# A change to a kernel

A Trainium2 kernel in Tile. Each change is traced through the code before it is run; then its result is given, and at the end why.

## The inputs

From the reference program:

~~~python
D_MODEL = 1024
BATCH = 1
SEQ = 1024
DEPTH = 4
CTX_LEN = 256
GRID_W = 64
N_MIXERS = 3
WIDTH = D_MODEL
POOL_WINDOWS = (2, 4, 8, 16)
N_POOL_GROUPS = 4
POOL_GROUP = WIDTH // N_POOL_GROUPS
HEAD_DIM = 64
N_HEADS = WIDTH // HEAD_DIM
WIN_ROWS_MAX = 8
WIN_COLS = 16
CONV_WIDTH = 3
EPS = 1e-6
N_POOL_LAYERS = (DEPTH + 2) // 3
N_NA_LAYERS = (DEPTH + 1) // 3
N_CONV_LAYERS = DEPTH // 3
kernel_name = "hybrid_pool_natten_shortconv_dit"
_drawn_inputs = setup_inputs
def setup_inputs(seed: int = 0) -> dict:
    key = jax.random.key(seed)
    ks = jax.random.split(key, 20)
    nrm = jax.random.normal
    d, w = D_MODEL, WIDTH
    return {
        "x": nrm(ks[0], (BATCH, SEQ, d), jnp.float32),
        "c": nrm(ks[1], (BATCH, d), jnp.float32),
        "ctx": nrm(ks[2], (BATCH, CTX_LEN, d), jnp.float32),
        "c_ctx": nrm(ks[3], (d,), jnp.float32),
        "norm_g": 1.0 + 0.02 * nrm(ks[4], (DEPTH, d), jnp.float32),
        "ada_w": 0.5 * d ** -0.5 * nrm(ks[5], (DEPTH, d, 3 * d), jnp.float32),
        "ada_b": 0.01 * nrm(ks[6], (DEPTH, 3 * d), jnp.float32),
        "pool_w_in": d ** -0.5 * nrm(ks[7], (N_POOL_LAYERS, d, 2 * w), jnp.float32),
        "pool_w_grp": POOL_GROUP ** -0.5 * nrm(ks[8], (N_POOL_LAYERS, N_POOL_GROUPS, POOL_GROUP, POOL_GROUP), jnp.float32),
        "pool_scale": 1.0 + 0.1 * nrm(ks[9], (N_POOL_LAYERS, w), jnp.float32),
        "pool_w_out": w ** -0.5 * nrm(ks[10], (N_POOL_LAYERS, w, d), jnp.float32),
        "na_w_in": d ** -0.5 * nrm(ks[11], (N_NA_LAYERS, d, 4 * w), jnp.float32),
        "na_rpb": 0.1 * nrm(ks[12], (N_NA_LAYERS, N_HEADS, 2 * WIN_ROWS_MAX - 1, 2 * WIN_COLS - 1), jnp.float32),
        "na_w_out": w ** -0.5 * nrm(ks[13], (N_NA_LAYERS, w, d), jnp.float32),
        "conv_w_in": d ** -0.5 * nrm(ks[14], (N_CONV_LAYERS, d, 4 * w), jnp.float32),
        "conv_dw": CONV_WIDTH ** -0.5 * nrm(ks[15], (N_CONV_LAYERS, CONV_WIDTH, w), jnp.float32),
        "conv_db": 0.01 * nrm(ks[16], (N_CONV_LAYERS, w), jnp.float32),
        "conv_w_out": w ** -0.5 * nrm(ks[17], (N_CONV_LAYERS, w, d), jnp.float32),
        "final_g": 1.0 + 0.02 * nrm(ks[18], (d,), jnp.float32),
    }
def setup_inputs(seed=0):
    import zlib
    import numpy as np
    out = dict(_drawn_inputs(seed))
    spreads = {}
    factors = {'ctx': 2.981,
     'norm_g': 4.291,
     'ada_b': 3.778,
     'na_rpb': 8.0,
     'conv_db': 64.0,
     'final_g': 8.147}
    for name, (base, spread) in spreads.items():
        noise = np.random.default_rng([zlib.crc32(name.encode()), seed]).standard_normal(out[name].shape)
        drawn = base * np.exp(spread * noise) if base else spread * noise
        out[name] = __import__('jax').numpy.asarray(drawn.astype(out[name].dtype))
    for name, factor in factors.items():
        out[name] = (out[name] * factor).astype(out[name].dtype)
    return out
~~~

## The kernel

This version passes the check below. Parts that the changes do not touch are left out, as marked.

~~~python
import itertools
import numpy as np
import concourse.bacc as bacc
import concourse.bass as bass
import concourse.tile as tile
from concourse import mybir
from concourse.bass_utils import run_bass_kernel_spmd
F32 = mybir.dt.float32
F32R = mybir.dt.float32r
BF16 = mybir.dt.bfloat16
I32 = mybir.dt.int32
AF = mybir.ActivationFunctionType
ALU = mybir.AluOpType
E = mybir.EngineType
P = 128
D = 1024
KT = D // P
SEQ = 1024
CTX = 256
HALF = 512
ROWS = 16
GW = 64
HEADS = 16
HD = 64
CB = 8
NB = GW // CB
DEPTH = 4
EPS = 1e-6
NEG = -1e30
MROWS = ROWS + 3 * CB
V_NG, V_AB, V_PS, V_CW, V_CB, V_FG = 0, 32, 128, 144, 168, 176
V_ALL = 184
class Tiles(list):
    def __init__(self):
        self.pairs = []
class Net:
    def __init__(self, tc, ins, out):
        self.tc, self.nc, self.i, self.out = tc, tc.nc, ins, out
        self.n = 0
    def nm(self, s):
        self.n += 1
        return f"{s}_{self.n}"
    def slot(self, shape, dt=F32):
        return self.pa.tile(shape, dt, tag="a", name=self.nm("a"))
    def small(self, shape, dt=F32, tag="sm", bufs=4):
        return self.pc.tile(shape, dt, tag=tag, name=self.nm(tag), bufs=bufs)
    SPAN = {0: (0, HALF), 1: (HALF, HALF), "a": (HALF, CTX), "b": (HALF + CTX, CTX), "c": (0, CTX)}
    def bank(self, shape=(P, HALF)):
        return self.pp.tile(list(shape), F32, tag="mm", name=self.nm("mm"), bufs=self.banks)
    def split(self, hi, lo, src, lo_engine=None):
        self.nc.scalar.activation(hi, src, AF.Copy)
        (lo_engine or self.nc.vector).tensor_tensor(lo, src, hi.bitcast(F32), op=ALU.subtract)
    def weight(self, src, c0=0, c1=1024, own=False, raw=None, lo_engine=None):
        nc = self.nc
        if raw is None:
            raw = self.pw.tile([P, 1024], F32, tag="raw", name=self.nm("raw"), bufs=3)
            nc.sync.dma_start(raw[:, c0:c1], src[:, c0:c1])
        if own:
            hi, lo = self.slot([P, 1024], F32R), self.slot([P, 1024], F32R)
        else:
            hi = self.pw.tile([P, 1024], F32R, tag="whi", name=self.nm("whi"))
            lo = self.pw.tile([P, 1024], F32R, tag="wlo", name=self.nm("wlo"))
        self.split(hi[:, c0:c1], lo[:, c0:c1], raw[:, c0:c1], lo_engine)
        self.background()
        return hi, lo
    def mm3(self, ps, w, h, ks, begin=True, end=True):
        t = self.nc.tensor
        ks = list(ks)
        for k in ks:
            wh, wl = w(k)
            hh, hl = h(k)
            t.matmul(ps, wh, hh, start=(begin and k == ks[0]), stop=False)
            t.matmul(ps, wh, hl, start=False, stop=False)
            t.matmul(ps, wl, hh, start=False, stop=(end and k == ks[-1]))
    def ahead(self, fetch, args):
        got = []
        for a in args:
            got.append(fetch(*a))
            if len(got) > 1:
                yield got.pop(0)
        yield got.pop(0)
    def wk(self, W):
        if callable(W):
            return W
        return lambda k: (W[0][:, k * P:(k + 1) * P], W[1][:, k * P:(k + 1) * P])
    def gemm(self, W, h, ch, ks=range(KT)):
        if ch not in h:
            self.flush()
        ps = self.bank()[:, :self.SPAN[ch][1]]
        self.mm3(ps, self.wk(W), lambda k: h[ch][k], ks)
        self.tick()
        return ps
    def later(self, delay, fn):
        self.hooks.append([delay, fn])
    def tick(self):
        if self.hooks:
            self.hooks[0][0] -= 1
            while self.hooks and self.hooks[0][0] <= 0:
                self.hooks.pop(0)[1]()
    def flush(self):
        while self.hooks:
            self.hooks.pop(0)[1]()
    def ada_tile(self, l, conds, j, raw=None):
        nc = self.nc
        if raw is None:
            raw = self.pw.tile([P, 1024], F32, tag="raw", name=self.nm("raw"), bufs=3)
            nc.sync.dma_start(raw[:], self.i["ada"][l, j])
        for c in conds:
            junk = self.small([P, 1024], BF16, tag="junk", bufs=1)
            b = V_AB + 24 * l + j
            nc.vector.tensor_tensor_reduce(
                out=junk[:], in0=raw[:], in1=self.sil[c][:], scale=1.0, scalar=self.vec[:, b:b + 1],
                op0=ALU.mult, op1=ALU.add, accum_out=self.AB[l, c][1][:, j:j + 1])
    def gain(self, l, c, k0=0, k1=KT):
        A, m = self.AB[l, c]
        g = V_NG + 8 * l
        self.nc.vector.scalar_tensor_tensor(A[:, k0:k1], m[:, KT + k0:KT + k1], 1.0, self.vec[:, g + k0:g + k1],
                                            op0=ALU.add, op1=ALU.mult)
    def ada_all(self, l, x_parts, c_parts=()):
        for part in (1, 0, 2):
            conds = [c for c, ps in (("x", x_parts), ("c", c_parts)) if part in ps]
            if not conds:
                continue
            for k in range(KT):
                self.ada_tile(l, conds, part * KT + k)
                yield
            if part == 1:
                for c in conds:
                    self.gain(l, c)
        yield
    def background(self, n=None):
        for _ in range(self.bg_rate if n is None else n):
            while self.bg:
                try:
                    next(self.bg[0])
                    break
                except StopIteration:
                    self.bg.pop(0)
    def finish_background(self):
        while self.bg:
            self.background(1)
    def gate(self, l, c="x"):
        return self.AB[l, c][1][:, 2 * KT:3 * KT]
    def sumsq_start(self, n):
        acc, sq = self.slot([P, 2, HALF]), self.slot([P, 2, HALF])
        return [acc[:, 0, :n], acc[:, 1, :n], sq[:, 0, :n], sq[:, 1, :n]], n
    def sumsq_add(self, st, x, k, engine=None, whole=True):
        acc, last, *sq = st[0]
        nc = self.nc
        if k in (0, KT - 1):
            nc.scalar.activation(last if k else acc, x, AF.Square)
        else:
            nc.scalar.activation(sq[k % 2], x, AF.Square)
            (engine or nc.gpsimd).tensor_tensor(acc, acc, sq[k % 2], op=ALU.add)
        if k == KT - 1:
            if whole:
                nc.vector.tensor_tensor(acc, acc, last, op=ALU.add)
            del st[0][1 if whole else 2:]
    def rstd_tokens(self, st):
        return self.rstd_chain(self.rstd_sums(st))
    def rstd_sums(self, st):
        parts, n = st
        ps = self.bank()
        for j in range(n // P):
            for s in parts:
                self.nc.tensor.matmul(ps[:, j:j + 1], s[:, j * P:(j + 1) * P], self.ones[:, 0:1],
                                      start=s is parts[0], stop=s is parts[-1])
        return ps, n
    def rstd_chain(self, sums):
        nc = self.nc
        ps, n = sums
        q = n // P
        v = self.small([P, 4], tag="nv", bufs=2)
        nc.vector.tensor_scalar(v[:, :q], ps[:, :q], 1.0 / D, EPS, op0=ALU.mult, op1=ALU.add)
        t = self.small([P, 4], I32, tag="nt", bufs=2)
        nc.vector.tensor_scalar(t[:, :q], v[:, :q].bitcast(I32), 1, None, op0=ALU.logical_shift_right)
        y = self.small([P, 4], tag="ny", bufs=4)
        nc.vector.tensor_scalar(y[:, :q].bitcast(I32), t[:, :q], -1.0, float(0x5F3759DF), op0=ALU.mult, op1=ALU.add)
        for _ in range(3):
            u = self.small([P, 4], tag="nu", bufs=2)
            nc.vector.tensor_tensor(u[:, :q], y[:, :q], y[:, :q], op=ALU.mult)
            nc.vector.scalar_tensor_tensor(u[:, :q], u[:, :q], -0.5, v[:, :q], op0=ALU.mult, op1=ALU.mult)
            y2 = self.small([P, 4], tag="ny", bufs=4)
            nc.vector.scalar_tensor_tensor(y2[:, :q], u[:, :q], 1.5, y[:, :q], op0=ALU.add, op1=ALU.mult)
            y = y2
        dg = self.slot([P, 4, P])
        for j in range(q):
            nc.vector.tensor_scalar(dg[:, j, :], self.ident[:], y[:, j:j + 1], None, op0=ALU.mult)
        return dg, n
    def rstd_spread(self, dg, n):
        bc = self.bank()
        for j in range(n // P):
            self.nc.tensor.matmul(bc[:, j * P:(j + 1) * P], self.ones[:], dg[:, j, :], start=True, stop=True)
        return bc[:, :n]
    def norm_later(self, xs, st, l, c, n, h, key, delays=(1, 2)):
        got = []
        self.later(delays[0], lambda: got.append(self.rstd_tokens(st)))
        def spread():
            got.append((self.rstd_spread(*got[0]), self.hparts(n)))
        def some(k0):
            rs, dst = got[1]
            for k in range(k0, k0 + 2):
                self.modulate_k(xs[k], rs, l, c, k, *dst[k], n, None, k % 2)
            if k0 + 2 == KT:
                h[key] = dst
        self.later(delays[1], lambda: (spread(), some(0)))
        for k in range(2, KT, 2):
            self.later(1, lambda k=k: some(k))
    def modulate_k(self, x, rs, l, c, k, hi, lo, n, pool=None, act=False):
        nc = self.nc
        A, m = self.AB[l, c]
        A, B = A[:, k:k + 1], m[:, k:k + 1]
        xh = self.pt.tile([P, HALF], F32, tag="t2", name=self.nm("xh"), bufs=3)[:, :n]
        nc.vector.tensor_tensor(xh, x, rs, op=ALU.mult)
        nc.scalar.activation(hi, xh, AF.Identity, bias=B, scale=A)
        if act:
            nc.scalar.activation(xh, xh, AF.Identity, bias=B, scale=A)
        else:
            nc.vector.tensor_scalar(xh, xh, A, B, op0=ALU.mult, op1=ALU.add)
        (nc.gpsimd if (k % 2 if pool is None else pool) else nc.vector).tensor_tensor(lo, xh, hi.bitcast(F32), op=ALU.subtract)
    def hparts(self, n=HALF):
        r = []
        if n == HALF:
            for k in range(KT):
                t = self.slot([P, 2, HALF], F32R)
                r.append((t[:, 0, :], t[:, 1, :]))
        else:
            for k in range(0, KT, 2):
                t = self.slot([P, 4, n], F32R)
                r += [(t[:, 0, :], t[:, 1, :]), (t[:, 2, :], t[:, 3, :])]
        return r
    def xtiles(self, n=HALF):
        r = Tiles()
        s = 1024 // n
        for k in range(0, KT, s):
            t = self.slot([P, s, n])
            r += [t[:, j, :] for j in range(s)]
            r.pairs += [t[:, j:j + 2, :] for j in range(0, s, 2)]
        return r
    def stats(self, xs, n, engine=None):
        st = self.sumsq_start(n)
        for k in range(KT):
            self.sumsq_add(st, xs[k], k, engine)
        return st
    def out_proj(self, wsrc, y, l, groups, xold, spill, order=range(KT), ks={}):
        nc = self.nc
        def fetch(group, k):
            use = ks.get((group[0], k), order)
            return self.weight(wsrc[k], P * min(use), P * max(use) + P)
        W = self.ahead(fetch, [(group, k) for group in groups for k in range(KT)])
        for group in groups:
            xn = {ch: self.xtiles(self.SPAN[ch][1]) for ch in group}
            st = {ch: self.sumsq_start(self.SPAN[ch][1]) for ch in group}
            for k in range(KT):
                Wk = next(W)
                for ch in group:
                    g = self.gate(l, "c" if ch == "c" else "x")
                    old = xold(ch, k)
                    ps = self.gemm(Wk, y, ch, ks.get((ch, k), order))
                    nc.vector.scalar_tensor_tensor(xn[ch][k], ps, g[:, k:k + 1], old, op0=ALU.mult, op1=ALU.add)
                    if spill is not None and ch != "c":
                        nc.sync.dma_start(spill[k, :, ch * HALF:(ch + 1) * HALF], xn[ch][k])
                    self.sumsq_add(st[ch], xn[ch][k], k, nc.vector if ch == "b" else None, ch != "b")
            for ch in group:
                yield ch, xn[ch], st[ch]
    def old_from(self, src):
        def f(ch, k):
            o, n = self.SPAN[ch]
            t = self.pt.tile([P, HALF], F32, tag="t2", name=self.nm("xo"), bufs=3)[:, :n]
            self.nc.sync.dma_start(t, self.i["ctxT"][k] if ch == "c" else src[k, :, o:o + n])
            return t
        return f
    POOL_ORDER = (6, 7, 4, 5, 2, 3, 0, 1)
    def pool_in(self, li, h, chunks, start=None):
        nc = self.nc
        win = self.i["pool_in"][li]
        y, yct, U, Uc, W = {}, {}, {}, {}, {}
        def put(t, ch, ps=None):
            kind, k = t
            if kind == "u" and k not in U:
                U[k] = self.pt.tile([P, 16 + SEQ + 16], F32, tag="U", name=self.nm("U"), bufs=3)
                nc.gpsimd.memset(U[k][:, 0:16], 0.0)
                nc.gpsimd.memset(U[k][:, 16 + SEQ:], 0.0)
            if kind == "g" and k not in y:
                sg = self.slot([P, 2, HALF])
                y[k] = {0: sg[:, 0, :], 1: sg[:, 1, :]}
                if "c" in chunks:
                    if k // 4 not in yct:
                        yct[k // 4] = self.slot([P, 4, CTX])
                    y[k]["c"] = yct[k // 4][:, k % 4, :]
            if kind == "u" and ch == "c":
                Uc[k] = self.pt.tile([P, 16 + CTX + 16], F32, tag="Uc", name=self.nm("Uc"), bufs=2)
                nc.gpsimd.memset(Uc[k][:, 0:16], 0.0)
                nc.gpsimd.memset(Uc[k][:, 16 + CTX:], 0.0)
            if ps is None:
                ps = self.gemm(W[t], h, ch)
            if kind == "g":
                nc.scalar.activation(y[k][ch], ps, AF.Silu)
            elif ch == "c":
                nc.scalar.activation(Uc[k][:, 16:16 + CTX], ps, AF.Copy)
            else:
                nc.scalar.activation(U[k][:, 16 + ch * HALF:16 + (ch + 1) * HALF], ps, AF.Copy)
        def weight(t, own=False):
            if t not in W:
                W[t] = self.weight(win[t[1] + (KT if t[0] == "g" else 0)], own=own)
        def mix(gi, ch, Wg):
            w = 2 << gi
# ... lines 308 to 318 left out
            for j, k in enumerate(ks):
# ... lines 320 to 323 left out
                while step < w:
                    length -= step
                    s = self.pt.tile([P, HALF + 16], F32, tag="S", name=self.nm("S"), bufs=4)
                    (nc.vector if j else nc.gpsimd).tensor_tensor(s[:, :length], prev[:, off:off + length],
                                            prev[:, off + step:off + step + length], op=ALU.add)
                    prev, off = s, 0
                    step *= 2
                e, m = 16 * gi, w // 2 - 1
                if ch in (0, "c"):
                    nc.vector.tensor_tensor(prev[:, 0:m + 1], prev[:, 0:m + 1], self.edge[:, e:e + m + 1], op=ALU.mult)
                if ch in (1, "c") and m:
                    nc.vector.tensor_tensor(prev[:, n - m:n], prev[:, n - m:n], self.edge[:, e + 8:e + 8 + m], op=ALU.mult)
                d = self.pt.tile([P, HALF], F32, tag="t2", name=self.nm("d"), bufs=3)[:, :n]
                nc.vector.scalar_tensor_tensor(d, prev[:, :n], 1.0 / w, u[:, 16 + t0:16 + t0 + n],
                                               op0=ALU.mult, op1=ALU.subtract)
                self.split(dp[j][0], dp[j][1], d)
            def products():
                for j, k in enumerate(ks):
                    ps = self.bank()[:, :n]
                    self.mm3(ps, lambda kk: tuple(x[:, (2 * j + kk) * P:(2 * j + kk + 1) * P] for x in Wg),
                             lambda kk: dp[kk], range(2))
                    nc.vector.scalar_tensor_tensor(y[k][ch], ps, self.vec[:, V_PS + 8 * li + k:V_PS + 8 * li + k + 1],
                                                   y[k][ch], op0=ALU.mult, op1=ALU.mult)
            return products
        tiles = lambda gi: [("u", 2 * gi), ("u", 2 * gi + 1), ("g", 2 * gi), ("g", 2 * gi + 1)]
        todo = [t for gi in (3, 2, 1, 0) for t in tiles(gi)]
        if start is not None:
            head = self.FIRST
            with self.tc.manual_schedule(engines={E.DVE, E.Activation, E.Pool, E.SP}):
                start(put, W)
        else:
            head = todo[:4]
            for t in head:
                weight(t, True)
        for ch in (chunks if start is None else chunks[2:]):
            for t in head[3:] + head[:3]:
                put(t, ch)
        mixes = []
        for t in todo:
            kind, k = t
            if t not in head:
                weight(t)
                self.bg_rate = 3
                for ch in chunks:
# ... lines 368 to 371 left out
            if kind == "u" and k % 2 == 1:
                Wg = self.weight(self.i["pool_grp"][li, k // 2], 0, 512)
                mixes += [mix(k // 2, ch, Wg) for ch in chunks]
        while mixes:
            mixes.pop(0)()
        return y
    def run(self):
        tc, nc = self.tc, self.nc
        self.bg, self.bg_rate, self.hooks, self.heads, self.qs = [], 2, [], {}, {}
        with tc.tile_pool(name="pc", bufs=1) as self.pc, \
                tc.tile_pool(name="pw", bufs=3) as self.pw, \
                tc.tile_pool(name="pa", bufs=33) as self.pa, \
                tc.tile_pool(name="dr", bufs=1, space=bass.MemoryType.DRAM) as self.dr:
            self.scratch()
            with tc.manual_schedule(engines={E.PE}):
                self.banks = 8
                with tc.tile_pool(name="pp", bufs=1, space=bass.MemoryType.PSUM) as self.pp:
                    with tc.tile_pool(name="pt", bufs=2) as self.pt:
# ... lines 390 to 395 left out
                with tc.tile_pool(name="pt2", bufs=1) as self.pt, \
                        tc.tile_pool(name="pp2", bufs=1, space=bass.MemoryType.PSUM) as self.pp:
# ... lines 398 to 401 left out
                with tc.tile_pool(name="pp3", bufs=1, space=bass.MemoryType.PSUM) as self.pp, \
                        tc.tile_pool(name="pt3", bufs=2) as self.pt:
                    self.rest(y)
    def consts(self):
        nc, i = self.nc, self.i
        self.sil, self.AB = {}, {}
        self.x0 = self.xtiles()
        for k in range(0, KT, 2):
            self.load_pair(self.x0, i["xT"], k, 0)
        self.ones = self.pc.tile([P, P], F32, name="ones")
        nc.vector.memset(self.ones[:], 1.0)
        start = self.small([P, 1], tag="mx", bufs=6)
        nc.scalar.activation(start[:], self.ones[:, 0:1], AF.Silu)
        busy = self.bank()
        for _ in range(26):
            nc.tensor.matmul(busy[:, :P], self.ones[:], self.ones[:], start=True, stop=True)
        self.vec = self.pc.tile([P, V_ALL], F32, name="vec")
        self.ident = self.pc.tile([P, P], F32, name="ident")
        self.edge = self.pc.tile([P, 64], F32, name="edge")
        nc.sync.dma_start(self.vec[:], i["vecs"])
        nc.sync.dma_start(self.ident[:], i["ident"])
        row = self.sil_row(0, "x")
        sq = [self.slot([P, 2, HALF]) for _ in range(4)]
        for j in range(3):
            nc.scalar.activation(sq[j][:], self.x0.pairs[j], AF.Square)
        nc.scalar.activation(sq[3][:, 0], self.x0[6], AF.Square)
        nc.vector.tensor_tensor(sq[0][:], sq[0][:], sq[1][:], op=ALU.add)
        nc.vector.tensor_tensor(sq[0][:, 0], sq[0][:, 0], sq[0][:, 1], op=ALU.add)
        nc.gpsimd.tensor_tensor(sq[2][:, 0], sq[2][:, 0], sq[2][:, 1], op=ALU.add)
        nc.vector.tensor_tensor(sq[3][:, 1], self.x0[7], self.x0[7], op=ALU.mult)
        nc.vector.tensor_tensor(sq[3][:, 0], sq[3][:, 0], sq[3][:, 1], op=ALU.add)
        ps = self.bank()
        for n, j in enumerate((0, 2, 3)):
            for q in range(4):
                nc.tensor.matmul(ps[:, 4 * n + q:4 * n + q + 1], sq[j][:, 0, q * P:(q + 1) * P], self.ones[:, 0:1],
                                 start=True, stop=True)
        tot = self.small([P, 4], tag="nu", bufs=2)
        nc.vector.tensor_reduce(tot[:], ps[:, 0:12].rearrange("p (n q) -> p q n", n=3), axis=mybir.AxisListType.X, op=ALU.add)
        self.dg0 = self.rstd_chain((tot, HALF))
        nc.scalar.activation(row, row, AF.Silu)
        for l, c in ((0, "x"), (0, "c"), (1, "x"), (1, "c"), (2, "x"), (3, "x")):
            self.AB[l, c] = (self.pc.tile([P, KT], F32, name=f"A{l}{c}"), self.pc.tile([P, 3 * KT], F32, name=f"M{l}{c}"))
    def load_pair(self, xs, src, k, off):
        n = HALF
        self.nc.sync.dma_start(xs.pairs[k // 2], src[k:k + 2, :, off:off + n].rearrange("k p n -> p k n"))
    def sil_row(self, r, c):
        t = self.pc.tile([P, D], F32, name=f"sil_{c}") if c == "x" else self.slot([P, D])
        self.nc.sync.dma_start(t[:], self.i["cc"][r])
        self.sil[c] = t
        return t[:]
    def scratch(self):
        d = self.dr
        self.x1 = d.tile([KT, P, SEQ], F32, name="x1")
        self.x2 = d.tile([KT, P, SEQ], F32, name="x2")
        self.x3 = d.tile([KT, P, SEQ], F32, name="x3")
        self.dq = [d.tile([2, HD, SEQ], F32R, name=f"dq{h}") for h in range(HEADS)]
        self.dk = [d.tile([2, P, SEQ], F32R, name=f"dk{h}") for h in range(HEADS // 2)]
        self.dkc = [d.tile([2, P, CTX], F32R, name=f"dkc{h}") for h in range(HEADS // 2)]
        self.dv = [d.tile([NB + 2, P, 4, P], F32R, name=f"dv{h}") for h in range(HEADS // 4)]
        self.dg = [d.tile([P, SEQ], F32, name=f"dgate{h}") for h in range(HEADS // 2)]
        self.dy = [d.tile([P, SEQ], F32, name=f"dy{h}") for h in range(HEADS // 2)]
        self.dmask = d.tile([2, MROWS, SEQ], F32R, name="dmask")
    def load_x(self, src, n, off=0):
        xs = self.xtiles(n)
        for k in range(KT):
            self.nc.sync.dma_start(xs[k], src[k, :, off:off + n])
        return xs
    FIRST = (("u", 6), ("u", 7), ("g", 6), ("g", 7), ("g", 4), ("g", 5))
    def layer0(self):
        nc, i = self.nc, self.i
        h = {}
        self.bg = [self.ada_all(0, (2,), (2,)), self.ada_all(1, (0, 1, 2), (0, 1))]
        y = self.pool_in(0, h, (0, 1, "c"), lambda put, W: self.start(h, put, W))
        self.finish_background()
        self.bg_rate = 2
        yp = {0: self.hparts(), 1: self.hparts(), "c": self.hparts(CTX)}
        for p in range(2):
            for k in self.POOL_ORDER:
                for hf in range(2):
                    src = y[k][hf].rearrange("p (r b c) -> p b r c", r=8, b=NB)[:, 4 * p:4 * p + 4]
                    dst = [t.rearrange("p (b r c) -> p b r c", b=4, r=ROWS)[:, :, 8 * hf:8 * hf + 8, :] for t in yp[p][k]]
                    self.split(dst[0], dst[1], src)
        for k in self.POOL_ORDER:
            self.split(yp["c"][k][0], yp["c"][k][1], y[k]["c"])
        hn = {}
        for ch, xn, st in self.out_proj(i["pool_out"][0], yp, 0, ((0,), (1, "c")), self.old_from(i["xP"]), self.x1, self.POOL_ORDER):
            c = "c" if ch == "c" else "x"
            self.norm_later(xn, st, 1, c, CTX if ch == "c" else HALF, hn, ch)
        return hn
    def start(self, h, put, W):
        nc, i = self.nc, self.i
        win = i["pool_in"][0]
        tiles = self.FIRST
        self.bg_rate = 0
        x0 = self.x0
        raws, wraw = {}, {}
        def fetch(k):
            for part in (1, 0):
                raws[part, k] = self.slot([P, 1024])
                nc.sync.dma_start(raws[part, k][:], i["ada"][0, part * KT + k])
        def fetch_w(j):
            wraw[j] = self.slot([P, 1024])
            nc.sync.dma_start(wraw[j][:], i["pool_first"][j])
        def ada(c, k):
            for part in (1, 0):
                self.ada_tile(0, [c], part * KT + k, raws.pop((part, k), None))
            self.gain(0, c, k, k + 1)
        def spread(dg):
            t = self.slot([P, HALF])
            nc.scalar.activation(t[:, :dg[1]], self.rstd_spread(*dg), AF.Copy)
            return t[:, :dg[1]]
        def split_weight(j):
            parts[j] = self.weight(None, own=j < 3, raw=wraw[j], lo_engine=nc.gpsimd)
        def block(t):
            def at(k):
                j, o = divmod(k * len(tiles) + tiles.index(t), KT)
                return tuple(p[:, o * P:(o + 1) * P] for p in parts[j])
            return at
        parts = {}
        for t in tiles:
            W[t] = block(t)
        fetch(0)
        fetch_w(0)
        fetch(1)
        fetch_w(1)
        fetch(2)
        fetch_w(2)
        split_weight(0)
        rs = self.rstd_spread(*self.dg0)
        ada("x", 0)
        h[0] = self.hparts()
        ps = {t: self.bank() for t in tiles}
        def products(k):
            for t in tiles:
                self.mm3(ps[t], self.wk(W[t]), lambda q: h[0][q], (k,), begin=k == 0, end=k == KT - 1)
        ahead = {0: 1, 1: 2, 2: 3, 4: 4, 5: 5}
        def step0(k):
            self.modulate_k(x0[k], rs, 0, "x", k, *h[0][k], HALF, k > 0, True)
            if k in ahead:
                split_weight(ahead[k])
            if k < KT - 1:
                ada("x", k + 1)
            if k + 3 < KT:
                fetch(k + 3)
                if k in (1, 2, 3):
                    fetch_w(k + 2)
        step0(0)
        for k in range(6):
            step0(k + 1)
            if k == 2:
                x1 = self.xtiles()
                for q in range(0, KT, 2):
                    self.load_pair(x1, i["xT"], q, HALF)
                st1 = self.sumsq_start(HALF)
            if k >= 3:
                for q in ((0, 1), (2, 3, 4), (5, 6, 7))[k - 3]:
                    self.sumsq_add(st1, x1[q], q, nc.vector, False)
            products(k)
        sums = self.rstd_sums(st1)
        step0(7)
        dg = self.rstd_chain(sums)
        products(6)
        rs1 = spread(dg)
        products(7)
        ps0 = ps
        row = self.sil_row(1, "c")
        nc.scalar.activation(row, row, AF.Silu)
        xc = self.load_x(i["ctxT"], CTX)
        stc = self.sumsq_start(CTX)
        nc.sync.dma_start(self.edge[:], i["edge"])
        h[1] = []
        def step1(k):
            t = self.slot([P, 2, HALF], F32R)
            h[1].append((t[:, 0, :], t[:, 1, :]))
            self.modulate_k(x1[k], rs1, 0, "x", k, *h[1][k], HALF, True, True)
            for q in (2 * k, 2 * k + 1):
                if q < KT:
                    self.sumsq_add(stc, xc[q], q, None, False)
        def fetch_c(k):
            raws[1, k] = self.slot([P, 1024]) if k < 6 else self.pw.tile([P, 1024], F32, tag="raw", name=self.nm("raw"), bufs=3)
            raws[0, k] = self.pw.tile([P, 1024], F32, tag="raw", name=self.nm("raw"), bufs=3)
            for part in (1, 0):
                nc.sync.dma_start(raws[part, k][:], i["ada"][0, part * KT + k])
        def stepc(k):
            self.modulate_k(xc[k], rsc, 0, "c", k, *h["c"][k], CTX, k < 6 and k % 2, k < 6 and k % 2)
        fetch_c(0)
        step1(0)
        step1(1)
        for t in tiles:
            put(t, 0, ps0[t])
        ps = {t: self.bank() for t in tiles}
        for k in range(KT):
            if k + 1 < KT:
                fetch_c(k + 1)
            ada("c", k)
            if k + 2 < KT:
                step1(k + 2)
            if k == 4:
                dg = self.rstd_chain(sums)
            if k == 5:
                h["c"] = self.hparts(CTX)
                rsc = spread(dg)
            if k >= 6:
                for q in (range(6) if k == 6 else (6, 7)):
                    stepc(q)
            for t in tiles:
                self.mm3(ps[t], self.wk(W[t]), lambda q: h[1][q], (k,), begin=k == 0, end=k == KT - 1)
            if k == 2:
                sums = self.rstd_sums(stc)
        for t in tiles:
            put(t, 1, ps[t])
        for r in range(2):
            a = self.slot([P, SEQ])
            b = self.slot([P, SEQ], F32R)
            nc.sync.dma_start(a[:MROWS, :], i["mask"][r])
            nc.scalar.activation(b[:MROWS, :], a[:MROWS, :], AF.Copy)
            nc.sync.dma_start(self.dmask[r].bitcast(F32), b[:MROWS, :].bitcast(F32))
    def store_kq(self, part, hp, ch, ps):
        nc = self.nc
        n = CTX if ch == "c" else HALF
        t = self.slot([P, 2, HALF], F32R)
        if part == "k":
            nc.scalar.activation(t[:, 0, :n], ps, AF.Copy)
            yield 1
            nc.vector.tensor_tensor(t[:, 1, :n], ps, t[:, 0, :n].bitcast(F32), op=ALU.subtract)
        else:
            nc.scalar.activation(t[:, 0, :n], ps, AF.Copy, scale=HD ** -0.5)
            yield 1
            nc.vector.scalar_tensor_tensor(t[:, 1, :n], ps, HD ** -0.5, t[:, 0, :n].bitcast(F32),
                                           op0=ALU.mult, op1=ALU.subtract)
        if part == "k":
            d = self.dkc[hp][:] if ch == "c" else self.dk[hp][:, :, ch * HALF:(ch + 1) * HALF]
            nc.sync.dma_start(d.rearrange("s d t -> d s t").bitcast(F32), t[:, :, :n].bitcast(F32))
        else:
            for a in range(2):
                d = self.dq[2 * hp + a][:, :, ch * HALF:(ch + 1) * HALF]
                nc.sync.dma_start(d.rearrange("s d t -> d s t").bitcast(F32), t[a * HD:(a + 1) * HD, :, :n].bitcast(F32))
        yield
    def kq_steps(self, pairs, h, early=None):
        nc = self.nc
        src = {"k": KT, "q": 0}
        items = []
        for hp in pairs:
            if early is not None and hp == pairs[-1]:
                order = ("kc", "k0", "q0", "k1", "q1")
            else:
                order = ("k0", "k1", "kc", "q0", "q1")
            items += [(o[0], hp, "c" if o[1] == "c" else int(o[1])) for o in order]
        W, store = {}, []
        for n, (part, hp, ch) in enumerate(items):
            for p, q, _ in items[n:n + 3]:
                if (p, q) not in W:
                    W[p, q] = self.weight(self.i["na_in"][src[p] + q], lo_engine=nc.gpsimd if hp else None)
            ps = self.bank()[:, :CTX if ch == "c" else HALF]
            for k in range(KT):
# ... lines 657 to 659 left out
                elif store and next(store[0], 0) is None:
                    store.pop(0)
                if early is not None and n >= len(items) - 2:
                    next(early, None)
                yield
# ... lines 665 to 667 left out
    def na_first(self, h):
        nc, i = self.nc, self.i
        def v_block(Wv, q, c):
# ... lines 671 to 680 left out
            t = self.pt.tile([P, HALF + 16], F32, tag="S", name=self.nm("v"), bufs=4)[:, :HALF]
            t = t.bitcast(F32R).rearrange("p (a s d) -> p a s d", a=4, s=2)
            pv = ps.rearrange("p (a d) -> p a d", a=4)
            nc.scalar.activation(t[:, :, 0, :], pv, AF.Copy)
            nc.vector.tensor_tensor(t[:, :, 1, :], pv, t[:, :, 0, :].bitcast(F32), op=ALU.subtract)
            nc.sync.dma_start(self.dv[q][c].bitcast(F32), t.rearrange("p a s d -> p a (s d)").bitcast(F32))
        Wv = {}
        blocks = [(0, (0, 1, 2, 3)), (1, (0, 1, 2, 3)), (0, (4, 5, 6, 7)), (1, (4, 5, 6, 7)), (0, (8, 9)), (1, (8, 9)),
                  (2, range(NB + 2)), (3, range(NB + 2))]
        for n, (q, cs) in enumerate(blocks):
            for q2, _ in blocks[n:n + 2]:
                if q2 not in Wv:
                    Wv[q2] = [self.weight(i["na_v"][q2, s], own=q2 == 1 or (q2, s) == (2, 1), lo_engine=nc.gpsimd if q2 > 1 else None) for s in range(2)]
            if n == 5:
                self.bg, self.bg_rate = [self.ada_all(2, (0, 1, 2))], 0
# ... lines 696 to 699 left out
        for _ in self.kq_steps((0,), h):
            pass
        Wg = self.ahead(lambda hp: self.weight(i["na_in"][3 * KT + hp]), [(hp,) for hp in range(KT)])
        for hp in range(KT):
            if hp == KT - 2:
                self.load_keys(0)
                self.load_queries(0, 0)
            W = next(Wg)
            t = self.slot([P, SEQ])
            for ch in (0, 1):
                nc.scalar.activation(t[:, ch * HALF:(ch + 1) * HALF], self.gemm(W, h, ch), AF.Silu)
            nc.sync.dma_start(self.dg[hp][:], t[:])
    RATE = 1.25
    EARLY = range(6)
    MORE = range(4)
    def y_rows(self, y, p):
        t = self.slot([P, 2, HALF], F32R)
        src = y.rearrange("p (b r c) -> p r b c", b=NB, r=ROWS)[:, 8 * p:8 * p + 8]
        hi, lo = t[:, 0, :], t[:, 1, :]
        self.split(hi.rearrange("p (r b c) -> p r b c", r=8, b=NB), lo.rearrange("p (r b c) -> p r b c", r=8, b=NB), src)
        return hi, lo
    def y_load(self, k):
        t = self.slot([P, SEQ])
        self.nc.sync.dma_start(t[:], self.dy[k][:])
        return t
    def x1_rows(self, ch, k):
        t = self.slot([P, SEQ])
        self.nc.sync.dma_start(t[:], self.x1[k])
        o = self.slot([P, HALF])
        dst = o.rearrange("p (r b c) -> p r b c", r=8, b=NB)
        src = t.rearrange("p (b r c) -> p r b c", b=NB, r=ROWS)[:, 8 * ch:8 * ch + 8]
        self.nc.scalar.activation(dst, src, AF.Copy)
        return o[:]
    def out_ahead(self):
        self.yp0, self.yp1, self.ys = [], [], {}
        n0, n1 = P * self.EARLY[0], P * self.EARLY[-1] + P
        self.wout = lambda n: self.weight(self.i["na_out"][n], n0, n1)
        self.ys = {k: self.y_load(k) for k in self.EARLY}
        self.W0 = self.wout(0)
# ... lines 739 to 745 left out
    def out_steps(self):
        nc = self.nc
        items = [(0, n) for n in range(KT)] + [(1, n) for n in self.MORE]
        tiles = self.xtiles()
        self.share = {(0, n): tiles[n] for n in range(KT)}
        W = [self.W0]
        for j, (ch, n) in enumerate(items):
            if j + 1 < len(items):
                W.append(self.wout(items[j + 1][1]))
            if ch and n % 2 == 0:
# ... lines 756 to 760 left out
            for k in self.EARLY:
# ... lines 762 to 765 left out
                if k == self.EARLY[-1]:
                    nc.vector.scalar_tensor_tensor(self.share[ch, n], ps[:], self.gate(1)[:, n:n + 1], old, op0=ALU.mult, op1=ALU.add)
                yield
    def load_keys(self, h):
        ld = lambda d, s: self.nc.sync.dma_start(d.bitcast(F32), s.bitcast(F32))
        KA, KB = (self.slot([P, SEQ], F32R) for _ in range(2))
        KC = self.slot([P, 1024], F32R)
        V = self.slot([P, NB, P], F32R)
# ... lines 774 to 778 left out
        ld(KB[0:HD], self.dk[hp][1, r])
        ld(KB[HD:HD + MROWS], self.dmask[1])
        ld(KC[0:HD, CTX:2 * CTX], self.dkc[hp][1, r])
        dv = self.dv[h // 4][:, :, h % 4]
# ... lines 783 to 785 left out
    def load_queries(self, h, f):
        ld = lambda d, s: self.nc.sync.dma_start(d.bitcast(F32), s.bitcast(F32))
        Q = self.slot([P, 2, HALF], F32R)
        s = slice(f * HALF, (f + 1) * HALF)
        ld(Q[:, 0, :], self.dq[h][:, :, s].rearrange("s d t -> (s d) t"))
        ld(Q[0:HD, 1, :], self.dq[h][0, :, s])
        ld(Q[HD:HD + MROWS, 1, :], self.dmask[0, :, s])
        self.qs[h, f] = Q
    def na_attend(self, hx):
        nc, i = self.nc, self.i
        hi = self.pt.tile([P, 6, 256], F32R, name="pthi")
        lo = self.pt.tile([P, 6, 256], F32R, name="ptlo")
        for t in (hi, lo):
            nc.gpsimd.memset(t[:, 0, P:2 * P].bitcast(F32), 0.0)
            nc.gpsimd.memset(t[:, 5, 0:P].bitcast(F32), 0.0)
        KK = HD + MROWS
        heads, qs, pairs, tiles = {}, {}, {}, {}
        ys = {}
        def load(h):
            if h not in self.heads:
                self.load_keys(h)
            bias = self.pt.tile([P, 384], F32, tag="bias", name=self.nm("bias"), bufs=2)
            nc.sync.dma_start(bias[:], i["bias"][h])
            heads[h] = self.heads.pop(h) + (bias,)
        def load_q(h, f):
            if (h, f) not in self.qs:
                self.load_queries(h, f)
            qs[h, f] = self.qs.pop((h, f))
        def span(b):
            kb0, kb1 = max(b - 1, 0), min(b + 1, NB - 1)
            return kb0, kb1, (kb1 - kb0 + 1) * P
        def logits(n):
# ... lines 818 to 827 left out
            Q = qs[h, b // 4]
            KA, KB, KC, V, bias = heads[h]
            kb0, kb1, L = span(b)
            S = self.pp.tile([P, 384], F32, tag="S", name=self.nm("S"), bufs=1)
            SC = self.pp.tile([P, CTX], F32, tag="SC", name=self.nm("SC"), bufs=1)
            q0 = slice((b % 4) * P, (b % 4 + 1) * P)
            k0 = slice(kb0 * P, kb0 * P + L)
            nc.tensor.matmul(S[:, 0:L], Q[:, 0, q0], KA[:, k0], start=True, stop=False)
            nc.tensor.matmul(S[:, 0:L], Q[0:KK, 1, q0], KB[0:KK, k0], start=False, stop=True)
            nc.tensor.matmul(SC[:], Q[:, 0, q0], KC[:, 0:CTX], start=True, stop=False)
            nc.tensor.matmul(SC[:], Q[0:HD, 1, q0], KC[0:HD, CTX:2 * CTX], start=False, stop=True)
            tiles[n] = (S, SC)
        def maximum(n):
            h, b = divmod(n, NB)
            bias = heads[h][4]
            S, SC = tiles[n]
            kb0, kb1, L = span(b)
            off = (kb0 - b + 1) * P
            lg = self.pt.tile([P, 640], F32, tag="lg", name=self.nm("lg"), bufs=1)
            mc = self.small([P, 1], tag="mx", bufs=6)
            nc.vector.tensor_scalar(lg[:, L:L + CTX], SC[:], -1.0, None, op0=ALU.mult, op1=ALU.min, accum_out=mc[:])
            nm = self.small([P, 1], tag="nmx", bufs=6)
            nc.vector.tensor_tensor_reduce(
                out=lg[:, 0:L], in0=S[:, 0:L], in1=bias[:, off:off + L], scale=-1.0, scalar=mc[:],
                op0=ALU.add, op1=ALU.min, accum_out=nm[:])
            tiles[n] = (lg, nm)
        def exponent(n):
            lg, nm = tiles[n]
            L = span(n % NB)[2]
            pr = self.pt.tile([P, 640], F32, tag="pr", name=self.nm("pr"), bufs=3)
            sm = self.small([P, 1], tag="ssum", bufs=6)
            nc.scalar.activation(pr[:, :L + CTX], lg[:, :L + CTX], AF.Exp, bias=nm[:], scale=-1.0, accum_out=sm[:])
            tiles[n] = (pr, sm)
        def normalise(n):
            h, b = divmod(n, NB)
            pr, sm = tiles[n]
            L = span(b)[2] + CTX
            rs = self.small([P, 1], tag="rsum", bufs=6)
            nc.vector.reciprocal(rs[:], sm[:])
            nc.gpsimd.tensor_scalar(pr[:, :L], pr[:, :L], rs[:], 1.0, op0=ALU.mult, op1=ALU.mult)
        def transpose(n):
            h, b = divmod(n, NB)
# ... lines 870 to 878 left out
            if nch > 4:
                parts.append((4, nch, self.pp.tile([P, P], F32, tag="TB", name=self.nm("TB"), bufs=1)))
            parts.append((0, min(nch, 4), self.pp.tile([P, 512], F32, tag="T", name=self.nm("T"), bufs=2)))
# ... lines 882 to 891 left out
        def remainder(n):
            for lv, tv, hv in tiles.pop(n):
                nc.vector.tensor_tensor(lv, tv, hv.bitcast(F32), op=ALU.subtract)
        def values(m):
            h, mp = divmod(m, 4)
            hp, a = divmod(h, 2)
            KC, V = heads[h][2:4]
            if a == 0 and mp == 0:
                pairs[hp] = self.slot([P, SEQ])
            O = pairs[hp]
            ops = self.pp.tile([P, 256], F32, tag="O", name=self.nm("O"), bufs=1)
# ... lines 903 to 922 left out
        N = HEADS * NB
        def at(f, n):
            if 0 <= n < N:
                f(n)
# ... lines 927 to 930 left out
        def fill(x):
            nonlocal due
            due += x
            while due >= 1:
                due -= 1
                next(dense, None)
# ... lines 937 to 957 left out
        def old1(ch, k):
            return self.share[ch, k] if (ch, k) in self.share else self.x1_rows(ch, k)
# ... lines 960 to 974 left out
        def finish(xn, ch, rs, k0, k1):
            o, n = self.SPAN[ch]
            for k in range(k0, k1):
                nc.vector.scalar_tensor_tensor(xn[k], xn[k], self.vec[:, V_FG + k:V_FG + k + 1], rs, op0=ALU.mult, op1=ALU.mult)
                if k % 2:
                    nc.sync.dma_start(self.out[k - 1:k + 1, :, o:o + n].rearrange("k p n -> p k n"), xn.pairs[k // 2])
# ... lines 981 to 993 left out
    def conv_in(self, h):
        nc, i = self.nc, self.i
        yp = {0: [], 1: []}
        for k in range(KT):
            z = self.pt.tile([P, SEQ + 2], F32, tag="U", name=self.nm("z"), bufs=3)
            nc.gpsimd.memset(z[:, 0:1], 0.0)
            nc.gpsimd.memset(z[:, SEQ + 1:SEQ + 2], 0.0)
            W = {q: self.weight(i["conv_in"][q * KT + k], own=k == 0 and q != 1) for q in ((1, 2, 3, 0) if k == 0 else (1, 2, 3))}
            cg, sg = self.slot([P, SEQ]), self.slot([P, SEQ])
            bg = {}
            def put(q, ch):
                s = slice(ch * HALF, (ch + 1) * HALF)
                ps = self.gemm(W[q], h, ch)
                if q == 0:
                    bg[ch] = ps
                elif q == 1:
                    nc.scalar.activation(cg[:, s], ps, AF.Copy)
                elif q == 2:
                    nc.vector.tensor_tensor(z[:, 1 + ch * HALF:1 + (ch + 1) * HALF], ps, cg[:, s], op=ALU.mult)
                else:
                    nc.scalar.activation(sg[:, s], ps, AF.Silu)
# ... lines 1015 to 1040 left out
def _edges():
    e = np.ones((P, 4, 16), np.float32)
    for gi in range(4):
        w = 2 << gi
        for t in range(w // 2):
            e[:, gi, t] = w / (t + w // 2)
        for j in range(w // 2 - 1):
            e[:, gi, 8 + j] = w / ((w // 2 - 1 - j) + w // 2)
    return e.reshape(P, 64)
def _masks():
    r, b, c = np.meshgrid(np.arange(ROWS), np.arange(NB), np.arange(CB), indexing="ij")
    row = r.transpose(1, 0, 2).reshape(-1)
# ... lines 1053 to 1071 left out
def _ntiles(w, cols=P):
    k, n = w.shape
    return np.ascontiguousarray(w.reshape(k // P, P, n // cols, cols).transpose(2, 1, 0, 3)).reshape(n // cols, P, -1)
def _interleave(w, tiles):
    b = w[tiles].reshape(len(tiles), P, KT, P).transpose(1, 2, 0, 3)
    return np.ascontiguousarray(b.reshape(P, len(tiles), D).transpose(1, 0, 2))
def _feat(a):
    f = a.reshape(-1, P)
    return np.ascontiguousarray(f.T)
def _blocks(xT):
    k = xT.shape[0]
    return np.ascontiguousarray(xT.reshape(k, P, ROWS, NB, CB).transpose(0, 1, 3, 2, 4)).reshape(k, P, SEQ)
def _bias(rpb):
    pad = np.zeros((HEADS, 31, 31), np.float32)
    pad[:, 8:23] = rpb
    r, c = np.divmod(np.arange(P), CB)
    dr = r[None, :] - r[:, None] + 15
    o = []
    for dl in (-1, 0, 1):
        dc = CB * dl + c[None, :] - c[:, None] + 15
        o.append(pad[:, dr, dc])
    return np.ascontiguousarray(np.concatenate(o, axis=2))
def kernel(x, c, ctx, c_ctx, norm_g, ada_w, ada_b, pool_w_in, pool_w_grp, pool_scale, pool_w_out,
           na_w_in, na_rpb, na_w_out, conv_w_in, conv_dw, conv_db, conv_w_out, final_g):
    A = lambda t: np.asarray(t)
# ... lines 1097 to 1122 left out
    ins = {k: nc.dram_tensor(f"in_{k}", v.shape, mybir.dt.from_np(v.dtype), kind="ExternalInput").ap()
           for k, v in arrays.items()}
    out = nc.dram_tensor("out_x", (KT, P, SEQ), F32, kind="ExternalOutput").ap()
# ... lines 1126 to 1131 left out
~~~

## The check

Each version is built for the chip and then run in the instruction-level simulator with its race detector on. The run must end, and the outputs must be finite and agree with the reference within bounds. A version can fail by a data race, a semaphore race, a deadlock, NaN or inf, wrong values, a read of memory that it has not written, or a refusal by the build. The simulator fills memory that was never written with NaN and refuses most reads of bytes that still belong to an earlier tile. Tile gives a tile its slot at its first write; tiles of one tag take their slots in the order in which the code first writes them, while other ready work may be reordered; a deadlock over slots is found when the kernel is built.

## Change 1, to the kernel above

~~~diff
--- before.py
+++ after.py
@@ -421,26 +421,32 @@
         nc.sync.dma_start(self.vec[:], i["vecs"])
         nc.sync.dma_start(self.ident[:], i["ident"])
         row = self.sil_row(0, "x")
+        self.dg0 = self.rstd_parts(self.squares(self.x0))
+        nc.scalar.activation(row, row, AF.Silu)
+        for l, c in ((0, "x"), (0, "c"), (1, "x"), (1, "c"), (2, "x"), (3, "x")):
+            self.AB[l, c] = (self.pc.tile([P, KT], F32, name=f"A{l}{c}"), self.pc.tile([P, 3 * KT], F32, name=f"M{l}{c}"))
+    def squares(self, x):
+        nc = self.nc
         sq = [self.slot([P, 2, HALF]) for _ in range(4)]
         for j in range(3):
-            nc.scalar.activation(sq[j][:], self.x0.pairs[j], AF.Square)
-        nc.scalar.activation(sq[3][:, 0], self.x0[6], AF.Square)
+            nc.scalar.activation(sq[j][:], x.pairs[j], AF.Square)
+        nc.scalar.activation(sq[3][:, 0], x[6], AF.Square)
         nc.vector.tensor_tensor(sq[0][:], sq[0][:], sq[1][:], op=ALU.add)
         nc.vector.tensor_tensor(sq[0][:, 0], sq[0][:, 0], sq[0][:, 1], op=ALU.add)
         nc.gpsimd.tensor_tensor(sq[2][:, 0], sq[2][:, 0], sq[2][:, 1], op=ALU.add)
-        nc.vector.tensor_tensor(sq[3][:, 1], self.x0[7], self.x0[7], op=ALU.mult)
+        nc.vector.tensor_tensor(sq[3][:, 1], x[7], x[7], op=ALU.mult)
         nc.vector.tensor_tensor(sq[3][:, 0], sq[3][:, 0], sq[3][:, 1], op=ALU.add)
+        return [sq[j][:, 0] for j in (0, 2, 3)]
+    def rstd_parts(self, parts):
+        nc = self.nc
         ps = self.bank()
-        for n, j in enumerate((0, 2, 3)):
+        for n, s in enumerate(parts):
             for q in range(4):
-                nc.tensor.matmul(ps[:, 4 * n + q:4 * n + q + 1], sq[j][:, 0, q * P:(q + 1) * P], self.ones[:, 0:1],
-                                 start=True, stop=True)
+                nc.tensor.matmul(ps[:, 4 * n + q:4 * n + q + 1], s[:, q * P:(q + 1) * P], self.ones[:, 0:1], start=True, stop=True)
         tot = self.small([P, 4], tag="nu", bufs=2)
-        nc.vector.tensor_reduce(tot[:], ps[:, 0:12].rearrange("p (n q) -> p q n", n=3), axis=mybir.AxisListType.X, op=ALU.add)
-        self.dg0 = self.rstd_chain((tot, HALF))
-        nc.scalar.activation(row, row, AF.Silu)
-        for l, c in ((0, "x"), (0, "c"), (1, "x"), (1, "c"), (2, "x"), (3, "x")):
-            self.AB[l, c] = (self.pc.tile([P, KT], F32, name=f"A{l}{c}"), self.pc.tile([P, 3 * KT], F32, name=f"M{l}{c}"))
+        nc.vector.tensor_reduce(tot[:], ps[:, 0:4 * len(parts)].rearrange("p (n q) -> p q n", n=len(parts)),
+                                axis=mybir.AxisListType.X, op=ALU.add)
+        return self.rstd_chain((tot, HALF))
     def load_pair(self, xs, src, k, off):
         n = HALF
         self.nc.sync.dma_start(xs.pairs[k // 2], src[k:k + 2, :, off:off + n].rearrange("k p n -> p k n"))
@@ -466,7 +472,7 @@
         for k in range(KT):
             self.nc.sync.dma_start(xs[k], src[k, :, off:off + n])
         return xs
-    FIRST = (("u", 6), ("u", 7), ("g", 6), ("g", 7), ("g", 4), ("g", 5))
+    FIRST = (("u", 6), ("u", 7), ("g", 6), ("g", 7), ("g", 4), ("g", 5), ("u", 4))
     def layer0(self):
         nc, i = self.nc, self.i
         h = {}
@@ -474,6 +480,12 @@
         y = self.pool_in(0, h, (0, 1, "c"), lambda put, W: self.start(h, put, W))
         self.finish_background()
         self.bg_rate = 2
+        for r in range(2):
+            a = self.slot([P, SEQ])
+            b = self.slot([P, SEQ], F32R)
+            nc.sync.dma_start(a[:MROWS, :], i["mask"][r])
+            nc.scalar.activation(b[:MROWS, :], a[:MROWS, :], AF.Copy)
+            nc.sync.dma_start(self.dmask[r].bitcast(F32), b[:MROWS, :].bitcast(F32))
         yp = {0: self.hparts(), 1: self.hparts(), "c": self.hparts(CTX)}
         for p in range(2):
             for k in self.POOL_ORDER:
@@ -511,7 +523,7 @@
             nc.scalar.activation(t[:, :dg[1]], self.rstd_spread(*dg), AF.Copy)
             return t[:, :dg[1]]
         def split_weight(j):
-            parts[j] = self.weight(None, own=j < 3, raw=wraw[j], lo_engine=nc.gpsimd)
+            parts[j] = self.weight(None, own=j < 4, raw=wraw[j], lo_engine=nc.gpsimd)
         def block(t):
             def at(k):
                 j, o = divmod(k * len(tiles) + tiles.index(t), KT)
@@ -534,35 +546,26 @@
         def products(k):
             for t in tiles:
                 self.mm3(ps[t], self.wk(W[t]), lambda q: h[0][q], (k,), begin=k == 0, end=k == KT - 1)
-        ahead = {0: 1, 1: 2, 2: 3, 4: 4, 5: 5}
         def step0(k):
             self.modulate_k(x0[k], rs, 0, "x", k, *h[0][k], HALF, k > 0, True)
-            if k in ahead:
-                split_weight(ahead[k])
-            if k < KT - 1:
+            if k + 1 < len(tiles):
+                split_weight(k + 1)
+            if k + 1 < KT:
                 ada("x", k + 1)
             if k + 3 < KT:
                 fetch(k + 3)
-                if k in (1, 2, 3):
-                    fetch_w(k + 2)
-        step0(0)
-        for k in range(6):
-            step0(k + 1)
-            if k == 2:
-                x1 = self.xtiles()
+                if k + 3 < len(tiles):
+                    fetch_w(k + 3)
+        x1 = self.xtiles()
+        for k in range(KT):
+            step0(k)
+            if k == 4:
                 for q in range(0, KT, 2):
                     self.load_pair(x1, i["xT"], q, HALF)
-                st1 = self.sumsq_start(HALF)
-            if k >= 3:
-                for q in ((0, 1), (2, 3, 4), (5, 6, 7))[k - 3]:
-                    self.sumsq_add(st1, x1[q], q, nc.vector, False)
+            if k == KT - 1:
+                parts1 = self.squares(x1)
             products(k)
-        sums = self.rstd_sums(st1)
-        step0(7)
-        dg = self.rstd_chain(sums)
-        products(6)
-        rs1 = spread(dg)
-        products(7)
+        rs1 = spread(self.rstd_parts(parts1))
         ps0 = ps
         row = self.sil_row(1, "c")
         nc.scalar.activation(row, row, AF.Silu)
@@ -610,12 +613,6 @@
                 sums = self.rstd_sums(stc)
         for t in tiles:
             put(t, 1, ps[t])
-        for r in range(2):
-            a = self.slot([P, SEQ])
-            b = self.slot([P, SEQ], F32R)
-            nc.sync.dma_start(a[:MROWS, :], i["mask"][r])
-            nc.scalar.activation(b[:MROWS, :], a[:MROWS, :], AF.Copy)
-            nc.sync.dma_start(self.dmask[r].bitcast(F32), b[:MROWS, :].bitcast(F32))
     def store_kq(self, part, hp, ch, ps):
         nc = self.nc
         n = CTX if ch == "c" else HALF
~~~

### Trace

**Step 1. The diff, in order.**
- `consts`: the square sums and the reduction move into `squares(x)` and `rstd_parts(parts)`; tags "a", "mm" and "nu", matmul columns `4 * n + q`.
- `FIRST` gains `("u", 4)`: seven tiles, so seven banks, seven `wraw` tiles and three U and Uc users.
- The mask block leaves `start` and goes after `pool_in`; two "a" slots per trip and `dmask`.
- `split_weight`: `own=j < 4`, so eight "a" slots for parts 0 to 3.
- `step0`: splits `k + 1`, fetches `k + 3`; one loop over eight k.
- `x1` is loaded at k == 4; the second half uses `squares` and `rstd_parts` in place of `sumsq_start`.

**Step 2. `squares` and `rstd_parts`.** Does the refactoring change the sums? The returned views are `sq[j][:, 0]` for j = 0, 2, 3. sq[0] holds pairs 0 and 1 folded, sq[2] holds pair 2 folded, sq[3] holds x[6] and x[7]. `4 * len(parts)` is 12, as before. For x1, `x.pairs` comes from `xtiles()`, which fills four pairs, and its loads at k == 4 precede `squares(x1)` at k == 7. `rstd_chain((tot, HALF))` takes q = 4. Each matmul is its own start and stop on its own column, so nothing accumulates. The values hold.

**Step 3. Weight blocks.** `block` uses `divmod(k * 7 + index, 8)`. For k = 0 the blocks are 0 to 6, in part 0. For k = 3 they are 21 to 27, in parts 2 and 3. For k = 7 they are 49 to 55, in part 6. `products(k)` needs part `(7k + 6) // 8`, at most k, and `step0(k)` has already split k + 1 while that is below 7. `wraw[3]` is fetched in `step0(0)` and split in `step0(2)`; `wraw[6]` is fetched in `step0(3)` and split in `step0(5)`. `_interleave` lays blocks out as k times the tile count plus tile, which matches. The call that fills `pool_first` lies in left-out lines of `kernel`, so its tile list cannot be checked.

**Step 4. PSUM banks.** `self.banks = 8`. `rs` holds one and `ps` seven; `busy` and the sums bank are free by then. After `step0(7)` the bank of `rs` is free, so `rstd_parts` takes it, and after its `tensor_reduce` the spread takes a bank. In the second half seven banks plus `sums`, then the spread, are again eight. No cycle arises over banks.

**Step 5. Uc.** The c puts now go g7, g4, g5, u4, u6, u7, g6, and Uc has `bufs=2`. Uc[4] and Uc[6] fill it, so Uc[7] waits. In `mix(3, "c")` trip j = 0 reads, by the printed lines, only one `u` at a time, so Uc[6] could free before Uc[7] is needed; lines 320 to 323 are left out. This stays possible but open, and it lies after `start`.

**Step 6. "a" slots in the first half.** `pa` has `bufs=33`. Inside `start`, `manual_schedule(engines={E.DVE, E.Activation, E.Pool, E.SP})` keeps those queues in code order, and the PE is held to it by the outer block. Do the two added slots fit? Live after `step0(0)`: x0 4, raws 4, wraw 2, parts 0 and 1 4, h[0] 1, which makes 15. After k = 4 with x1 loaded: h[0] 5, parts 8, x0 2, x1 4, raws 4 (k = 6 and 7), wraw[6] 1, together 24. After k = 7: h[0] 8, parts 8, x1 4, plus four squares make 24. All fit.

**Step 7. "a" slots in the second half.** What cannot be released during `start`?
- h[0], 8 slots: tiles outside `head` still need chunk 0, by `ps = self.gemm(W[t], h, ch)`.
- parts 0 to 3, 8 slots: `put(t, "c")` after `start` multiplies with W.
- The row for c, 1 slot: `self.slot([P, D])`, read by every `ada("c", k)` and by later background work.

Before the k loop there are also rs1 1, xc 2, raws[1,0] 1, stc 2, h[1] 2 and x1 3 (pair 0 is finished by `step1(1)`). The puts add four `sg`. The total is 8+8+1+1+2+1+2+2+3+4 = 32.

k = 0: `fetch_c(1)` makes 33, `ada("c", 0)` frees one, h[1][2] makes 33.
k = 1: `fetch_c(2)` must wait on SP until `ada("c", 1)` on DVE frees raws[1,1]. DVE depends on nothing behind that wait, so this resolves. In `step1(3)` the DVE multiply `xh` finishes x1 pair 1 before ACT first writes h[1][3], so 33 holds. The sq tile of stc then frees, leaving 32.
k = 2: after `fetch_c(3)`, `ada` and h[1][4] the count is 33; `rstd_sums(stc)` frees acc, leaving 32.
k = 3: `fetch_c(4)`, `ada`, x1 pair 2 freed, h[1][5]: 32.
k = 4: `fetch_c(5)` 33, `ada("c", 4)` 32, h[1][6] 33.

**Step 8. The next first write.** At k == 4 follows `dg = self.rstd_chain(sums)`, whose `dg = self.slot([P, 4, P])` is first written by DVE. Live then: h[0] 8, parts 8, h[1] 7, sg 4, xc 2, x1 1, rs1 1, row 1, raws[1,5] 1, which is 33. A 34th slot is needed. Who could free one?
- raws[1,5]: `ada("c", 5)`, on DVE behind the blocked write.
- x1's last pair and rs1: the `xh` multiply of `step1(7)`, on DVE behind it.
- xc: `stepc`, which needs rsc, made from this very dg.
- parts, h and sg: work after `start`; on the PE it stands behind `products` with h[1][7], which needs `step1(7)`.

Every release stands behind the waiting DVE instruction. This is a cycle.

**Step 9. Counter-check against the passing code.** With `own=j < 3` there are two fewer: dg is the 32nd slot. Its later peak, `stepc(6)`, is h[0] 8, h[1] 8, h["c"] 4, parts 6, sg 4, row 1, xc 1, rsc 1, exactly 33. The model agrees with a pool that just fits, and the same point would now need 35. Moving the mask block frees only slots used after that peak, so it does not pay for the two extra.

**Step 10. Remaining place.** The moved masks still write both `dmask` rows before `na_first` begins through `load_keys` and `load_queries`; their value does not change.

**Step 11. Forecast.** The certain fault is the slot cycle at `dg` for k == 4, which the code order of `start` leaves no way around; the Uc question comes later and is only possible. The build should find the deadlock over tag "a".

Verdict before the run: it deadlocks (chance of passing: 5 in 100).

### Result

The version deadlocked.

~~~text
DeadlockException: Deadlock detected!
Tile Uc_222_1227 (needed by I-1228, InstMemset from kernel.py::293) is waiting for a slot of tag 'Uc' of pool 'pt' (bufs=2); all of that tag's slots are held by Uc_218_1169, Uc_220_1198.
Tile U_266_1379 (needed by I-1380, InstMemset from kernel.py::282) is waiting for a slot of tag 'U' of pool 'pt' (bufs=3); all of that tag's slots are held by U_133_698, U_134_702, U_140_715.
Tile a_188_918 (needed by I-919, InstTensorScalarPtr from kernel.py::188) is waiting for a slot of tag 'a' of pool 'pa' (bufs=33); all of that tag's slots are held by a_120_652, a_122_659, a_123_662, a_124_663, a_129_679, a_131_688, a_135_706, a_137_709, a_138_711, a_139_713, a_152_735, a_158_775, a_164_814, a_171_855, a_173_882, a_177_891, a_32_266, a_33_267, a_37_280, a_38_281, a_39_282, a_40_283, a_41_284, a_42_285, a_43_286, a_44_287, a_55_298, a_57_304, a_58_305, a_65_345, a_66_346, a_73_386, a_74_387.
Tile raw_201_987 (needed by I-989, InstDMACopy from kernel.py::587) is waiting for a slot of tag 'raw' of pool 'pw' (bufs=3); all of that tag's slots are held by raw_174_883, raw_189_942, raw_190_943.
If the tiles on a line above must be live at the same time, raise bufs= for their tag or give some of them another tag.
  line 1123, in kernel: with tile.TileContext(nc) as tc:
~~~

## Trying a fix

Step 8 found it: `a_188_918`, needed by I-919 from `kernel.py::188`, is `dg` at k == 4, the 34th claim on 33 slots; step 9 puts the later peak at 35. Two claims must leave tag "a". Idle tag "S" can hold the spreads and `xc[4:]`. The `Uc_222_1227` line is step 5.

~~~diff
--- before.py
+++ after.py
@@ -357,5 +357,5 @@
                 weight(t, True)
         for ch in (chunks if start is None else chunks[2:]):
-            for t in head[3:] + head[:3]:
+            for t in head[3:6] + head[:3] + head[6:]:
                 put(t, ch)
         mixes = []
@@ -520,5 +520,5 @@
             self.gain(0, c, k, k + 1)
         def spread(dg):
-            t = self.slot([P, HALF])
+            t = self.pt.tile([P, HALF + 16], F32, tag="S", name=self.nm("S"), bufs=4)
             nc.scalar.activation(t[:, :dg[1]], self.rstd_spread(*dg), AF.Copy)
             return t[:, :dg[1]]
@@ -570,5 +570,11 @@
         row = self.sil_row(1, "c")
         nc.scalar.activation(row, row, AF.Silu)
-        xc = self.load_x(i["ctxT"], CTX)
+        t = self.slot([P, 4, CTX])
+        xc = [t[:, q, :] for q in range(4)]
+        for q in range(2):
+            t = self.pt.tile([P, HALF + 16], F32, tag="S", name=self.nm("S"), bufs=4)
+            xc += [t[:, :CTX], t[:, CTX:HALF]]
+        for q in range(KT):
+            nc.sync.dma_start(xc[q], i["ctxT"][q])
         stc = self.sumsq_start(CTX)
         nc.sync.dma_start(self.edge[:], i["edge"])
~~~

At k == 4 `dg` becomes slot 32, and `stepc(6)` needs exactly 33. Tag "S" holds `rs1`, two `xc` tiles and `rsc`: four of four, with no added space. Putting u4 last lets Uc[6] and Uc[7] be written together. The risk is the first `yct` write, a 34th claim; the PE can finish the seven context products in eight banks and release eight weight slots. Left-out lines of `mix` keep some doubt. Chance of passing: 77 in 100.

The patched version passed the check.

The run confirms that the patch cures the slot cycle, with seven tiles in `FIRST` and `own=j < 4` kept; the patched version was not run on a chip. The three hunks ran together, so the need to put u4 last is not proven. Given up: tag "S" is partly held into `stepc(7)`. `rsc`, 256 columns, would also fit tag "Uc" with 288, untried.

## Why change 1 failed

Tile gives a slot at the first write and frees it after the last use. On a queue held to code order, a write that waits for a slot therefore deadlocks once every release depends on a later instruction of its own queue. `manual_schedule` in `pool_in` fixes those queues to code order during `start`, so the DVE cannot go round the wait. Six tiles with three owned parts left two slots more, which protected these lines.

On a chip. The build stops while the instructions are being ordered, so no program exists and nothing reaches a chip.

The trace in hindsight. Steps 7 and 8 decided it, and step 9's recount of the later peak holds as well. Step 3's doubt over `pool_first` is settled: the patched version, with the same seven tiles, agrees with the reference. Step 5's order of Uc[4], Uc[6] and Uc[7] fits the message, but the patched version writes u4 last, so whether the old order would have been a cycle of its own stays open.

To carry over. When a change keeps more tiles of a shared tag live at once, recount the live tiles at every later first write of that tag, small temporaries included, and check whether every release depends on that write, for instance by standing behind it on an engine held to code order.
